# A change to a kernel

A Trainium2 kernel in raw Bass. Each change is traced through the code before it is run; then its result is given, and at the end why.

## The inputs

From the reference program:

~~~python
D_MODEL = 1024
BATCH = 1
SEQ = 1024
DEPTH = 1
DN_HEAD_DIM = 64
DN_WIDTH = D_MODEL // 4
DN_HEADS = DN_WIDTH // DN_HEAD_DIM
DN_CONV = 4
DN_CHUNK = 64
AT_HEAD_DIM = 64
AT_WIDTH = D_MODEL // 2
AT_HEADS = AT_WIDTH // AT_HEAD_DIM
WINDOWS = ((128, 1), (512, 4), (2048, 16))
AT_BLOCK = 128
N_BUCKETS = 32
MAX_DISTANCE = 2048
CV_WIDTH = D_MODEL // 4
CV_KERNEL = 31
MIX_WIDTH = DN_WIDTH + AT_WIDTH + CV_WIDTH
N_IN = 4 * DN_WIDTH + 2 * DN_HEADS + 3 * AT_WIDTH + 2 * CV_WIDTH
N_GROUPS = 4
EXPERTS_PER_GROUP = 8
N_EXPERTS = N_GROUPS * EXPERTS_PER_GROUP
TOP_K = 2
D_EXPERT = D_MODEL // 2
MOE_BLOCK = 128
NEG_INF = -1e30
EPS = 1e-6
kernel_name = 'hymba_style_deltanet_dilated_conformer_hmoe'
_drawn_inputs = setup_inputs
def setup_inputs(seed: int = 0) -> dict:
    key = jax.random.key(seed)
    ks = jax.random.split(key, 24)
    L = DEPTH
    def nrm(k, shape, scale):
        return jax.random.normal(k, shape, jnp.float32) * scale
    dt = jnp.exp(jax.random.uniform(ks[5], (L, DN_HEADS), minval=math.log(1e-3), maxval=math.log(1e-1)))
    return {
        'x': nrm(ks[0], (BATCH, SEQ, D_MODEL), 1.0),
        'norm_mix': 1.0 + nrm(ks[1], (L, D_MODEL), 0.02),
        'w_in': nrm(ks[2], (L, D_MODEL, N_IN), D_MODEL ** -0.5),
        'dn_conv': nrm(ks[3], (L, DN_CONV, 3 * DN_WIDTH), DN_CONV ** -0.5),
        'dn_a_log': jnp.log(jax.random.uniform(ks[4], (L, DN_HEADS), minval=1.0, maxval=16.0)),
        'dn_dt_bias': dt + jnp.log(-jnp.expm1(-dt)),
        'dn_out_norm': 1.0 + nrm(ks[6], (L, DN_HEAD_DIM), 0.02),
        'at_q_norm': 1.0 + nrm(ks[7], (L, AT_HEAD_DIM), 0.02),
        'at_k_norm': 1.0 + nrm(ks[8], (L, AT_HEAD_DIM), 0.02),
        'rel_bias': nrm(ks[9], (N_BUCKETS, AT_HEADS), 0.5),
        'cv_dw': nrm(ks[10], (L, CV_KERNEL, CV_WIDTH), CV_KERNEL ** -0.5),
        'cv_dw_bias': nrm(ks[11], (L, CV_WIDTH), 0.02),
        'cv_ln_g': 1.0 + nrm(ks[12], (L, CV_WIDTH), 0.02),
        'cv_ln_b': nrm(ks[13], (L, CV_WIDTH), 0.02),
        'w_out': nrm(ks[14], (L, MIX_WIDTH, D_MODEL), MIX_WIDTH ** -0.5),
        'norm_ffn': 1.0 + nrm(ks[15], (L, D_MODEL), 0.02),
        'router_group_w': nrm(ks[16], (L, D_MODEL, N_GROUPS), D_MODEL ** -0.5),
        'router_group_b': nrm(ks[17], (L, N_GROUPS), 0.01),
        'router_expert_w': nrm(ks[18], (L, D_MODEL, N_EXPERTS), D_MODEL ** -0.5),
        'router_expert_b': nrm(ks[19], (L, N_EXPERTS), 0.01),
        'ex_gate': nrm(ks[20], (L, N_EXPERTS, D_MODEL, D_EXPERT), D_MODEL ** -0.5),
        'ex_up': nrm(ks[21], (L, N_EXPERTS, D_MODEL, D_EXPERT), D_MODEL ** -0.5),
        'ex_down': nrm(ks[22], (L, N_EXPERTS, D_EXPERT, D_MODEL), D_EXPERT ** -0.5),
    }
def setup_inputs(seed=0):
    import zlib
    import numpy as np
    out = dict(_drawn_inputs(seed))
    spreads = {}
    factors = {'dn_out_norm': 12.251,
     'at_q_norm': 8.0,
     'at_k_norm': 6.009,
     'cv_ln_g': 11.572,
     'cv_ln_b': 4.465,
     'router_group_b': 17.519,
     'router_expert_b': 12.344,
     'norm_ffn': 3.178}
    for name, (base, spread) in spreads.items():
        noise = np.random.default_rng([zlib.crc32(name.encode()), seed]).standard_normal(out[name].shape)
        drawn = base * np.exp(spread * noise) if base else spread * noise
        out[name] = jnp.asarray(drawn.astype(out[name].dtype))
    for name, factor in factors.items():
        out[name] = (out[name] * factor).astype(out[name].dtype)
    return out
~~~

## The kernel

This version passes the check below. Parts that the changes do not touch are left out, as marked.

~~~python
import math
from contextlib import ExitStack
import numpy as np
import concourse.bass as bass
from concourse import mybir
F32 = mybir.dt.float32
U32 = mybir.dt.uint32
ALU = mybir.AluOpType
ACT = mybir.ActivationFunctionType
AX = mybir.AxisListType
P = 128
SEQ = 1024
# ... lines 13 to 28 left out
EXPERTS = GROUPS * PER_GROUP
# ... lines 30 to 32 left out
C_ID, C_TRI, C_ONE, C_NEG, C_BD = 0, P, 2 * P, 3 * P, 4 * P
C_IOTA = C_BD + P
C_E = C_IOTA + P
C_J = C_E + EXPERTS
C_TOK = C_J + 8
C_HALF = C_TOK + TILES
C_J128 = C_HALF + 8
# ... lines 40 to 54 stand in the diff
        elif kind == "T":
            passes.append(("three", (next(ranks["three"]), 0), (next(ranks["one"]), 0)))
        elif kind == "P":
            passes.append(("halves", (next(ranks["two"]), 0), (next(ranks["two"]), 0)))
        elif whole == 0:
            passes.append(("three", (0, 1), (next(ranks["one"]), 0)))
        elif whole == 1:
            passes.append(("halves", (1, 1), (next(ranks["two"]), 0)))
        else:
            passes.append(("three", (next(ranks["three"]), 0), (whole, 1)))
    return passes
PASSES = expert_passes()
NP = len(PASSES)
EXTRA = 20
SLOTS = NP + EXTRA
BLOCKS = {"whole": ((0, 128, 0),), "halves": ((0, 64, 0), (64, 128, 1)),
          "three": ((0, 32, 0), (32, 64, 0), (64, 96, 0), (96, 128, 1))}
OF_KIND = {kind: [n for n in range(NP) if PASSES[n][0] == kind] for kind in BLOCKS}
BY_KIND = OF_KIND["whole"] + OF_KIND["three"] + OF_KIND["halves"]
COLUMN = [BY_KIND.index(n) for n in range(NP)]
N_WHOLE, N_THREE = len(OF_KIND["whole"]), len(OF_KIND["three"])
# ... lines 76 to 78 left out
N_BUFFERS = 9
def weight_plan():
    products = []
    for n in range(NP):
        products += [("gate", n), ("up", n)] + ([("down", n - 1)] if n else [])
    products.append(("down", NP - 1))
    first, last = {}, {}
    for at, (part, n) in enumerate(products):
        for s in experts_of(n):
# ... lines 88 to 94 stand in the diff
        loads.append((part, s, b, uses[b], products[at] if at >= 0 else None))
        free.append((last[part, s], b))
    return loads
WEIGHT_LOADS = weight_plan()
BUFFER = {(part, s): b for part, s, b, _, _ in WEIGHT_LOADS}
LANDED = {(part, s): 16 * use for part, s, _, use, _ in WEIGHT_LOADS}
M_KEY, M_EYE, M_PLACE = 0, EXPERTS, 2 * EXPERTS
NMOE = M_PLACE + RANKED
# ... lines 103 to 117 left out
def shape_constants():
    j, i = np.arange(P)[:, None], np.arange(P)[None, :]
    cols = [(i == j), (j <= i), np.ones((P, P)), np.where(j <= i, 0.0, NEG)]
    cols.append(i // HD == j // HD)
    cols.append(np.broadcast_to(i, (P, P)))
    cols.append(np.broadcast_to(np.arange(EXPERTS), (P, EXPERTS)))
    cols.append(np.broadcast_to(np.arange(8), (P, 8)))
    cols.append(np.arange(P)[:, None] + P * np.arange(TILES)[None, :])
    cols.append(np.full((P, 8), -0.5))
    cols.append(np.broadcast_to(P * np.arange(8), (P, 8)))
    cols.append(np.broadcast_to(np.where(np.arange(8), P * np.arange(8), 1e9), (P, 8)))
    cols.append(np.broadcast_to(np.tile(np.arange(EXPERTS), 8), (P, 256)))
    return np.ascontiguousarray(np.concatenate([np.asarray(c, np.float32) for c in cols], 1))
def order_constants():
    part, e = np.arange(P)[:, None], np.arange(EXPERTS)[None, :]
    mine, block = part % EXPERTS, part // EXPERTS
    sides = ([(s, 0) for s in range(EXPERTS)] + [PASSES[n][1] for n in BY_KIND] + [PASSES[n][2] for n in BY_KIND[N_WHOLE:]])
# ... lines 135 to 142 stand in the diff
    rel = SEQ - 1 - np.arange(NREL)
    exact = N_BUCKETS // 2
    d = np.maximum(rel, 1).astype(np.float32)
    log_bucket = exact + (np.log(d / np.float32(exact)) / np.float32(math.log(MAX_DISTANCE / exact))
# ... lines 147 to 153 left out
def projection_steps():
    steps = [(0, "gate", c, n) for c in (0, 1) for n in (0, 1)]
# ... lines 156 to 163 left out
STEPS = projection_steps()
# ... lines 165 to 182 left out
def mixer_schedule():
    attention = []
    for m in range(N_STEPS + 1):
        if m + 1 < N_STEPS:
            attention.append((("scores", m + 1, 0), 0.45))
        if m:
            attention.append((("values", m - 1), 0.3 * (attention_step(m - 1)[1] + 1) + 0.5))
            if m % 4 == 0:
                attention.append((("att", m // 4 - 1), 0))
        attention.append(("slot", 0))
        if m < N_STEPS:
            attention.append((("turn", m), 0.3 * (attention_step(m)[1] + 1) + 0.5))
            if m % 4 == 3:
                attention.append((("rz", m // 4), 0))
        if m + 1 < N_STEPS and len(score_chunks(m + 1)) > 1:
            attention.append((("scores", m + 1, 1), 0.45))
        if m < N_STEPS and m % 4 == 3:
            attention.append((("zt", m // 4), 0.5))
        attention.append(("slot", 0))
    pieces = []
    phases = (TILES + 1) * DN_LAG
    for phase in range(phases):
        i, k = divmod(phase, DN_LAG)
        at = phase / phases
        if i:
            pieces.append((("dn", i - 1, k + DN_LAG), at))
        if i < TILES:
            pieces.append((("dn", i, k), at + 0.5 / phases))
    first = [("scores", 0, c) for c in range(len(score_chunks(0)))]
    out = []
    for t in range(TILES):
        out.append(("v", t))
        if t >= TILES - 1 - len(first) and first:
            out.append(first.pop(0))
    out += first
    total, done = 0.97 * sum(c for _, c in attention), 0
# ... lines 219 to 229 left out
def build(nc, a, out, debug_stop=None):
    ctx = ExitStack()
    with ctx:
        def sem(name):
            return ctx.enter_context(nc.semaphore(name))
        arena = ctx.enter_context(nc.sbuf_tensor("arena", [P, 53200], F32))
        ps = ctx.enter_context(nc.psum_tensor("ps", [P, 8, 512], F32))
        def cut(at, *dims):
            size = int(np.prod(dims))
            flat = arena[:, at:at + size]
            if len(dims) == 1:
                return flat
            names = "abcd"[:len(dims)]
            return flat.rearrange("p (%s) -> p %s" % (" ".join(names), " ".join(names)),
                                  **{n: d for n, d in zip(names[1:], dims[1:])})
        A, B, C, DV, E, F, G, H, I, J = 0, 8192, 16512, 24704, 28800, 34964, 41108, 43220, 45328, 47376
# ... lines 246 to 257 left out
        cst = cut(J, NCONST)
# ... lines 259 to 302 left out
        assert K + 3840 <= 53200
# ... lines 304 to 306 left out
        w_out = [cut(at, D) for at in (C, C + SEQ, C + 2 * SEQ, C + 4 * SEQ, C + 5 * SEQ, C + 6 * SEQ, B, B + D)]
        xs = cut(A, 2, D)
        g_ffn = cut(B + 2048, D)
        router = cut(B + 3072, KC, 8 + EXPERTS)
        logits = cut(B + 3400, TILES, 8 + EXPERTS)
# ... lines 312 to 316 left out
        gtop_i = cut(r0 + 128, TILES, 8).bitcast(U32)
        em = cut(r0 + 192, TILES, EXPERTS)
        etop = cut(r0 + 448, TILES, 8)
        etop_i = cut(r0 + 512, TILES, 8).bitcast(U32)
# ... lines 321 to 332 left out
        before = cut(r0 + 1664, TILES, EXPERTS)
        rtmp = cut(r0 + 2176, 2, 2, EXPERTS)
        e_count = cut(r0 + 2432, EXPERTS)
# ... lines 336 to 346 left out
        tok_of = cut(r1 + 864, SLOTS).bitcast(U32)
        dst_of = cut(r1 + 928, SLOTS).bitcast(U32)
        ov_e_f = cut(r1 + 784, EXTRA)
        ov_e = cut(r1 + 804, EXTRA).bitcast(U32)
        n_ov = cut(r1 + 824, 8).bitcast(U32)
        gates = cut(r1 + 840, 2, TILES)
        tok_b = cut(r1 + 856, 2).bitcast(U32)
        dst_t = cut(r1 + 862, 2)
        row_b = cut(r1 + 858, 2).bitcast(U32)
        gate_b = cut(r1 + 1006, 2).bitcast(U32)
        moe_at = A + 7168
        moe_c = cut(moe_at, NMOE)
        assert NMOE <= 144 and RANKED <= 72
        codeT = cut(moe_at + 144, P)
        perm = cut(moe_at + 272, RANKED)
        key_row = cut(moe_at + 344, EXPERTS)
        key_tmp = cut(moe_at + 376, EXPERTS)
        key_col = cut(moe_at + 408, 1)
        rank_col = cut(moe_at + 409, 1)
        rank_diag = cut(moe_at + 410, EXPERTS)
        rank_row = cut(moe_at + 442, EXPERTS)
        covered = cut(moe_at + 474, EXPERTS)
        covered_p = cut(moe_at + 506, EXPERTS)
        expert_of = cut(moe_at + 538, EXPERTS).bitcast(U32)
        row_gate = cut(moe_at + 570, NP + 2)
        left_code = cut(moe_at + 600, 256)
# ... lines 373 to 379 stand in the diff
        weights_at = (E, E + WSIZE, C, C + WSIZE, E + 2 * WSIZE, C + 2 * WSIZE, B + WSIZE, B, A)
        w_in_buf = [cut(at, KC, DE) for at in weights_at]
        w_down_buf = [cut(at, FC, D) for at in weights_at]
        hg = cut(G, 2, D)
# ... lines 384 to 390 left out
        ident = cst[:, C_ID:C_ID + P]
        tri = cst[:, C_TRI:C_TRI + P]
        ones = cst[:, C_ONE:C_ONE + P]
        negm = cst[:, C_NEG:C_NEG + P]
        bd = cst[:, C_BD:C_BD + P]
        half_neg = cst[:, C_HALF:C_HALF + 8]
# ... lines 397 to 503 left out
        rank_mm = sem("rank_mm")
        hots_done = sem("hots_done")
        list_v = sem("list_v")
        list_mm = sem("list_mm")
        slots_ready = sem("slots_ready")
        sides_ready = sem("sides_ready")
# ... lines 510 to 515 stand in the diff
        experts_known = sem("experts_known")
        weights_in = [sem(f"weights_in{n}") for n in range(N_BUFFERS)]
        extra_in = [sem(f"extra_in{n}") for n in range(2)]
        extra_down_in = [sem(f"extra_down_in{n}") for n in range(2)]
# ... lines 520 to 546 left out
        def sides_of(n):
            return {"whole": ((0, 128),), "three": ((0, 96), (96, 128)), "halves": ((0, 64), (64, 128))}[PASSES[n][0]]
        def landed_from(u, last):
            return 16 * sum(len(sides_of(n)) for n in range(last + 1) if n % 2 == u)
        def extras_loop(eng, body, before_them=None):
            more = eng.value_load(n_ov[0:1, 0:1], min_val=0, max_val=EXTRA)
# ... lines 553 to 559 left out
        def act_taken(step):
            glu = [n for n, s in enumerate(STEPS[:step + 1]) if s[1] == "glu"]
            return (dve_took, len(glu)) if STEPS[step][1] == "glu" else (act_took, step + 1 - len(glu))
        group_end = {g: max(n for n, s in enumerate(STEPS) if s[0] == g) + 1 for g in range(6)}
# ... lines 564 to 580 left out
        for ev in SCHEDULE:
            if ev[0] == "turn":
                TURNS += [("p", ev[1], g, c) for g, c in turn_groups(ev[1])]
            elif ev[0] == "zt":
                TURNS.append(("z", ev[1], 0, 4))
        TAKER = ["v" if (n % 2 and TURNS[n][0] == "p") else "a" for n in range(len(TURNS))]
        def taken(idx):
            who = TAKER[idx]
            return (s_turned_a if who == "a" else s_turned_v), TAKER[:idx + 1].count(who)
        first_turn = {}
        last_turn = {}
        for n, (kind, m, g, c) in enumerate(TURNS):
# ... lines 593 to 601 left out
        def _(sp):
            sp.dma_start(cst, a["constants"]).then_inc(consts_in, 16)
            for t in range(TILES):
                sp.dma_start(x_all[:, t, :], a["x"][t * P:(t + 1) * P, :]).then_inc(x_in[t], 16)
            for g, (c0, width) in enumerate(WGROUPS):
# ... lines 607 to 659 left out
            sp.dma_start(moe_c, a["order"]).then_inc(order_in, 16)
            sp.wait_ge(s_turned_a, TAKER.count("a"))
            sp.wait_ge(s_turned_v, TAKER.count("v"))
# ... lines 663 to 666 left out
            sp.wait_ge(d_dve, len(DVE_ORDER))
            sp.wait_ge(d_pe, len(PE_ORDER))
            used = {"gate": gate_mm, "up": up_mm, "down": down_mm}
            def load_weights(part, buf, expert, landed):
# ... lines 671 to 677 stand in the diff
                sp.dma_start(h2_dram[t * P:(t + 1) * P, :], h2s[:, t % 2, :]).then_inc(h2_out[t % 2], 16)
                if t + 2 < TILES:
                    sp.wait_ge(x2_out[t % 2], 16 * (t // 2 + 1))
                    sp.wait_ge(x2_sq, t + 1)
# ... lines 682 to 692 stand in the diff
                        sp.wait_ge(x2_out[u], 16 * TILES // 2)
                    sp.wait_ge(x2_sq, TILES)
                    sp.wait_ge(route_v, 1)
                elif weights_at[b] == A:
                    sp.wait_ge(gates_done, 1)
                expert = sp.value_load(expert_of[0:1, s:s + 1], min_val=0, max_val=EXPERTS - 1)
                load_weights(part, b, expert, weights_in[b])
            sp.wait_ge(extras_ready, 1)
            sp.wait_ge(down_mm, NP)
            def extra_weights(slot, u, pair):
                expert = sp.value_load(ov_e[0:1, bass.ds(2 * pair + u, 1)], min_val=0, max_val=EXPERTS - 1)
                sp.wait_ge(up_mm, slot - 1)
                load_weights("gate", u, expert, extra_in[u])
                load_weights("up", 2 + u, expert, extra_in[u])
                sp.wait_ge(down_mm, slot - 1)
                load_weights("down", 4 + u, expert, extra_down_in[u])
# ... lines 709 to 711 left out
        def _(pe):
            mm, tr = nc.tensor.matmul, nc.tensor.transpose
            pe.wait_ge(consts_in, 16)
            for t in range(TILES):
# ... lines 716 to 718 left out
                for half in range(2):
                    for c in range(4):
                        k = 4 * half + c
                        last = tr(ps[:, 2 * (t % 2) + half, c * P:(c + 1) * P], x_all[:, t, k * P:(k + 1) * P], ident)
# ... lines 723 to 725 left out
            for c in range(3):
                last = mm(ps[0:AT_HEADS, 5 + c, 0:384], par[0:N_BUCKETS + 1, P_RB:P_RB + AT_HEADS],
# ... lines 728 to 730 left out
            def turn_qk(j):
# ... lines 732 to 734 left out
                for c in range(4):
                    last = tr(ps[:, 4 + j % 2, c * P:(c + 1) * P], stage[:, j % 2, c * P:(c + 1) * P], ident)
                last.then_inc(qk_turned, 1)
            def sums_of_squares():
                pe.wait_ge(gate_v, 2)
                pe.wait_ge(cv_varsb, 1)
                mm(ps[:, 6, 0:32], tri, g_col, start=True, stop=True)
                mm(ps[:, 6, 32:64], ones, g_col, start=True, stop=True)
                pe.wait_ge(dn_squared, 4)
                heads = bd[:, 0:P:HD]
                for t in range(TILES):
                    for c in range(4):
                        at = 64 + (c // 2) * 32 + 4 * t + 2 * (c % 2)
                        last = mm(ps[:, 6, at:at + 2], dn_sq[:, c, t * P:(t + 1) * P], heads, start=True, stop=True)
                last.then_inc(sums_mm, 1)
            def chunk_decay(t):
# ... lines 751 to 755 left out
                for h in range(4):
                    mm(ps[:, 7, h * P:(h + 1) * P], g_col[:, 4 * t + h:4 * t + h + 1].to_broadcast([P, P]), tri,
                       start=True, stop=True)
                for c in range(4):
                    last = tr(ps[:, 6, c * P:(c + 1) * P], dconv[:, 2 + c, t * P:(t + 1) * P], ident)
                last.then_inc(chunk_pe, 1)
            def chunk_gram(t):
                pe.wait_ge(chunk_v, 2 * t + 1)
                for h in range(4):
                    rows = slice(HD * (h % 2), HD * (h % 2) + HD)
                    k_t = dconv[rows, 2 + h // 2, t * P:(t + 1) * P]
                    last = mm(ps[:, 6 + h % 2, (h // 2) * P:(h // 2 + 1) * P], k_t, k_t, start=True, stop=True)
                last.then_inc(chunk_pe, 1)
            def project(n):
                g, kind, c, m = STEPS[n]
# ... lines 771 to 894 left out
            for ev in SCHEDULE:
# ... lines 896 to 899 left out
                elif ev[0] == "scores":
# ... lines 901 to 907 left out
                    for hh in range(2):
                        rows = slice(HD * hh, HD * hh + HD)
                        last = mm(ps[:, 6 + hh, 0:w], qkT[rows, 0, pair, i * P:(i + 1) * P],
# ... lines 911 to 914 left out
                elif ev[0] == "turn":
# ... lines 916 to 918 left out
                    for g, cnt in turn_groups(m):
                        if idx >= 2:
                            pe.wait_ge(*taken(idx - 2))
                        for c in range(cnt):
# ... lines 923 to 925 left out
                            last = tr(ps[:, TB + idx % 2, c * P:(c + 1) * P], prob[m % 2][:, hh, b * P:(b + 1) * P], ident)
                        last.then_inc(s_turn, 1)
                        idx += 1
                elif ev[0] == "values":
# ... lines 930 to 937 left out
                    for b in range(i + 1):
                        for hh in range(2):
                            j = hh * (i + 1) + b
                            last = mm(ps[HD * hh:HD * hh + HD, PV, i % 4 * P:(i % 4 + 1) * P],
# ... lines 942 to 944 left out
                elif ev[0] == "zt":
# ... lines 946 to 948 left out
                    for c in range(4):
                        last = tr(ps[:, TB + idx % 2, c * P:(c + 1) * P], rzx[:, c * P:(c + 1) * P], ident)
# ... lines 951 to 956 left out
            def out_rows(t, half):
                if t >= 2 and half == 0:
                    pe.wait_ge(x2_done, t - 1)
                for k in range(KC):
                    last = mm(ps[:, 2 * (t % 2) + half, :], mixT(k, t),
# ... lines 962 to 964 left out
            def turn_x2(t):
# ... lines 966 to 968 left out
                for k in range(KC):
                    last = tr(ps[:, 4 + k // 4, (k % 4) * P:(k % 4 + 1) * P], xs[:, t % 2, k * P:(k + 1) * P], ident)
                last.then_inc(h2_turned, 1)
            def logits_of(t):
# ... lines 973 to 979 left out
                for k in range(KC):
                    last = mm(ps[:, 6, 0:8 + EXPERTS], h2T[:, t % 2, k, :], router[:, k, :], start=(k == 0), stop=(k == KC - 1))
                last.then_inc(logit_mm, 1)
            def ranks_of(t, at=64):
                pe.wait_ge(hots_done, t + 1)
                if t:
# ... lines 986 to 991 stand in the diff
                last.then_inc(rank_mm, 1)
            def list_of(t):
                for m in (2 * t, 2 * t + 1):
                    pe.wait_ge(list_v, m + 1)
                    mm(ps[:, 7, 0:256], r_hot[:, m % 2, :], r_val[:, m % 2, :], start=(m == 0), stop=(m == 2 * TILES - 1))\
                        .then_inc(list_mm, 1)
            def experts_by_rank():
                pe.wait_ge(order_done, 1)
                mm(ps[:, 4, 0:EXPERTS], cst[0:EXPERTS, C_TOK:C_TOK + 1].to_broadcast([EXPERTS, P]), perm[0:EXPERTS, 0:EXPERTS],
                   start=True, stop=True)
                mm(ps[:, 4, 40:40 + EXPERTS], ones[0:EXPERTS, :], rank_diag[0:EXPERTS, :], start=True, stop=True)\
                    .then_inc(order_mm, 1)
            def rows_by_rank():
                pe.wait_ge(codeT_done, 1)
                tr(ps[0:2 * EXPERTS, 5, 128:256], code[:, 0:2 * EXPERTS], ident).then_inc(list_mm, 1)
                pe.wait_ge(codeT_done, 2)
                both = slice(0, 2 * EXPERTS)
                mm(ps[:, 5, 0:NP], codeT[both, :], perm[both, EXPERTS:EXPERTS + NP], start=True, stop=True)
                right = EXPERTS + NP
                mm(ps[96:P, 5, N_WHOLE:N_WHOLE + N_THREE], codeT[both, 0:32], perm[both, right:right + N_THREE],
                   start=True, stop=True)
                mm(ps[64:P, 5, N_WHOLE + N_THREE:NP], codeT[both, 0:64], perm[both, right + N_THREE:RANKED],
# ... lines 1014 to 1018 left out
            for t in range(TILES):
                out_rows(t, 0)
                if t:
                    turn_x2(t - 1)
                if t >= 2:
                    ranks_of(t - 2)
                out_rows(t, 1)
                if t:
                    logits_of(t - 1)
                if t >= 2:
                    list_of(t - 2)
            turn_x2(TILES - 1)
            logits_of(TILES - 1)
# ... lines 1032 to 1038 left out
            def turn_rows(slot, u, landed):
# ... lines 1040 to 1042 left out
                for k in range(KC):
                    last = tr(ps[:, k // 4, (k % 4) * P:(k % 4 + 1) * P], hg[:, u, :].rearrange("p (c k) -> p k c", k=KC)[:, k, :], ident)
                last.then_inc(rows_turned, 1)
            def turn_act(slot):
                pe.wait_ge(act_done, slot + 1)
                at_least(pe, actT_done, slot)
                for k in range(FC):
                    last = tr(ps[:, 4, k * P:(k + 1) * P], act_g.rearrange("p (c k) -> p k c", k=FC)[:, k, :], ident)
                last.then_inc(act_turned, 1)
            def times_weights(to, rowsT, n_k, weights, blocks, cols):
                for k in range(n_k):
                    for r0, r1, buf in blocks:
                        last = mm(ps[r0:r1, to, :], rowsT[:, k, r0:r1], weights[buf][:, k, cols],
                                  start=(k == 0), stop=(k == n_k - 1))
                return last
            def landed_for(part, n):
                for s in experts_of(n):
                    pe.wait_ge(weights_in[BUFFER[part, s]], LANDED[part, s])
                return [(r0, r1, BUFFER[part, PASSES[n][1 + side][0]]) for r0, r1, side in BLOCKS[PASSES[n][0]]]
            def gate_up(n):
# ... lines 1063 to 1065 left out
                blocks = landed_for("gate", n)
                times_weights(2, hgT[:, n % 2], KC, w_in_buf, blocks, slice(0, DE)).then_inc(gate_mm, 1)
                at_least(pe, act_done, n)
                blocks = landed_for("up", n)
                times_weights(3, hgT[:, n % 2], KC, w_in_buf, blocks, slice(0, DE)).then_inc(up_mm, 1)
            def down(n):
                pe.wait_ge(actT_done, n + 1)
                at_least(pe, y_v, n)
                blocks = landed_for("down", n)
# ... lines 1075 to 1082 stand in the diff
                if n + 1 < NP:
                    turn_rows(n + 1, (n + 1) % 2, 16 * ((n + 1) // 2 + 1))
                if n:
                    down(n - 1)
                turn_act(n)
            down(NP - 1)
# ... lines 1089 to 1107 left out
        def _(v):
            tt, ts, stt = nc.vector.tensor_tensor, nc.vector.tensor_scalar, nc.vector.scalar_tensor_tensor
# ... lines 1110 to 1121 left out
            for n, (g, kind, c, m) in enumerate(STEPS):
                if kind == "glu":
# ... lines 1124 to 1128 left out
            for c in range(2):
                ts(yc[:, c, :], ypad[:, c, 0:SEQ], par[:, P_CVW + c * CV_TAPS:P_CVW + c * CV_TAPS + 1],
                   par[:, P_CVB + c:P_CVB + c + 1], ALU.mult, ALU.add).then_inc(tap_done, 1)
            for tap in range(1, CV_TAPS):
                for c in range(2):
                    v.wait_ge(tap_done, 2 * tap + c - 1)
                    col = P_CVW + c * CV_TAPS + tap
                    stt(yc[:, c, :], ypad[:, c, tap:tap + SEQ], par[:, col:col + 1], yc[:, c, :],
                        ALU.mult, ALU.add).then_inc(tap_done, 1)
            v.wait_ge(cv_mean, 1)
            for half in range(2):
                for c in range(2):
                    seg = yc[:, c, half * 512:(half + 1) * 512]
                    last = stt(seg, ps[:, 6 + half, :], -1.0 / CV_W, seg, ALU.mult, ALU.add)
            last.then_inc(cv_centred, 1)
            def dn_conv(c):
# ... lines 1145 to 1147 left out
                ts(dconv[:, c, :], dpad[:, c, 0:SEQ], par[:, w0:w0 + 1], None, ALU.mult)
                for tap in range(1, DN_TAPS):
                    nc.vector.drain()
                    last = stt(dconv[:, c, :], dpad[:, c, tap:tap + SEQ], par[:, w0 + tap:w0 + tap + 1], dconv[:, c, :],
# ... lines 1152 to 1198 left out
            for j in range(16):
# ... lines 1200 to 1226 left out
                if j < 8:
                    ts(ss2[:, j % 2, :], ss2[:, j % 2, :], HD * EPS, None, ALU.add).then_inc(qk_ss, 1)
                else:
                    ts(ss2[:, j % 2, :], ss2[:, j % 2, :], 1.0 / HD, EPS, ALU.mult, ALU.add).then_inc(qk_ss, 1)
# ... lines 1231 to 1243 left out
            for c in range(31):
                below, done = 31 - c, c + 1
# ... lines 1246 to 1261 left out
            def dn(i, k):
# ... lines 1263 to 1316 left out
                elif piece == "osum":
# ... lines 1318 to 1320 left out
                    stt(dss[:, 0:4], dss[:, 0:4], 1.0 / HD, q_eps[:, ti], ALU.mult, ALU.add).then_inc(d_dve, 1)
# ... lines 1322 to 1328 left out
            for ev in SCHEDULE:
                if ev[0] == "scores":
# ... lines 1331 to 1349 left out
                    else:
# ... lines 1351 to 1354 left out
                        ts(nmx[:, m % 2, :], mx[:, m % 2, 0, :], -1.0, None, ALU.mult).then_inc(s_max, 1)
# ... lines 1356 to 1390 left out
            def gained(t):
# ... lines 1392 to 1394 left out
                stt(h2s[:, t % 2, :], xs[:, t % 2, :], rs[:, t:t + 1], g_ffn, ALU.mult, ALU.mult).then_inc(h2_done, 1)
            def choose(t):
                v.wait_ge(logit_mm, t + 1)
                v.wait_ge(x2_rs, t + 1)
                stt(logits[:, t, :], ps[:, 6, 0:8 + EXPERTS], rs[:, t:t + 1], par[:, P_RBIAS:P_RBIAS + 8 + EXPERTS],
# ... lines 1400 to 1403 left out
                nc.vector.max_index(gtop_i[:, t, :], gtop[:, t, :], logits[:, t, 0:8])
                if t:
                    tt(before[:, t, :], before[:, t - 1, :], hots[:, t - 1, :], ALU.add)
                nc.vector.drain()
                tt(g_hot[:, t, :], cst[:, C_J:C_J + 4], gtop_i[:, t, 0:1].to_broadcast([P, 4]), ALU.is_equal)
                nc.vector.drain()
                ts(g_hot[:, t, :], g_hot[:, t, :], -1.0, -NEG, ALU.add, ALU.mult)
# ... lines 1411 to 1416 left out
                nc.vector.max_index(etop_i[:, t, :], etop[:, t, :], em[:, t, :])
                nc.vector.drain()
                tt(hot[:, :, t, :], bc_f(cst[:, C_E:C_E + EXPERTS], 2), bc_h(etop_i[:, t, 0:2], EXPERTS), ALU.is_equal)
# ... lines 1420 to 1422 left out
            def place(t0, n):
                ts_, last = slice(t0, t0 + n), t0 + n == TILES
                v.wait_ge(rank_mm, t0 + n)
                ranks = ps[:, 6, 64:64 + 32 * n].rearrange("p (t e) -> p t e", t=n)
                over_choice = lambda x: x.unsqueeze(1).to_broadcast([P, 2, n, x.shape[2]])
# ... lines 1428 to 1434 stand in the diff
                if last:
                    v.wait_ge(order_in, 16)
                    stt(key_row, e_count, float(EXPERTS), moe_c[:, M_KEY:M_KEY + EXPERTS], ALU.mult, ALU.add)
                nc.vector.drain()
                tt(jhot[:, :, ts_, :], over_block(rk_k[:, :, ts_]), blocks(C_THR), ALU.is_gt)
                if last:
                    stt(key_tmp, key_row, 1.0, moe_c[:, M_EYE:M_EYE + EXPERTS], ALU.mult, ALU.mult, accum_out=key_col)
                nc.vector.drain()
                nc.vector.tensor_reduce(jn[:, :, ts_], jhot[:, :, ts_, :], AX.X, ALU.add)
                if last:
                    stt(key_tmp, key_row, key_col, ones[:, 0:EXPERTS], ALU.is_gt, ALU.mult, accum_out=rank_col)
                nc.vector.drain()
                if last:
                    tt(perm, moe_c[:, M_PLACE:M_PLACE + RANKED], rank_col.to_broadcast([P, RANKED]), ALU.is_equal)
                    ts(rank_diag, moe_c[:, M_EYE:M_EYE + EXPERTS], rank_col, None, ALU.mult)
                stt(rmod[:, :, ts_], jn[:, :, ts_], -float(P), rk_k[:, :, ts_], ALU.mult, ALU.add)
                tt(jhot[:, :, ts_, :], over_block(jn[:, :, ts_]), blocks(C_J), ALU.is_equal)
# ... lines 1452 to 1454 left out
                for c in range(2):
                    stt(jhot[:, c, ts_, :], cst[:, C_TOK + t0:C_TOK + t0 + n].unsqueeze(2).to_broadcast([P, n, 8]),
                        float(c * SEQ + 1), jhot[:, c, ts_, :], ALU.add, ALU.mult)
                nc.vector.drain()
                for t in range(t0, t0 + n):
                    for c in range(2):
                        at_least(v, list_mm, 2 * t + c - 1)
                        ts(r_hot[:, c, :], cst[:, C_IOTA:C_IOTA + P], rmod[:, c, t:t + 1], -1.0, ALU.subtract, ALU.is_equal)
                        tt(r_val[:, c, :].rearrange("p (j e) -> p e j", j=8), bc_h(hot[:, c, t, :], 8),
                           bc_f(jhot[:, c, t, :], EXPERTS), ALU.mult)
                        nc.vector.drain().then_inc(list_v, 1)
                        if last and (t, c) == (t0, 0):
# ... lines 1467 to 1472 stand in the diff
            tt(router, router, par[:, P_GFFN:P_GFFN + KC].unsqueeze(2).to_broadcast([P, KC, 8 + EXPERTS]), ALU.mult)
            nc.vector.drain().then_inc(router_sb, 1)
            for t in range(TILES):
                residual(t)
                if t:
                    choose(t - 1)
# ... lines 1479 to 1484 stand in the diff
            tt(e_diff, etop[:, :, 1], etop[:, :, 0], ALU.subtract)
            nc.vector.drain().then_inc(route_v, 1)
            def rows_of_blocks(first, last):
                b = slice(first, last)
                ts(tok_f[:, b], slots[:, b], float(SEQ), -float(SEQ), ALU.is_ge, ALU.mult)
                ts(dst_f[:, b], slots[:, b], 0.0, 4.0 * SEQ, ALU.is_lt, ALU.mult)
# ... lines 1491 to 1497 left out
            nc.vector.tensor_copy(rank_row, ps[:, 4, 40:40 + EXPERTS])
            v.wait_ge(order_mm, 2)
            ts(slots[:, 0:NP], ps[:, 5, 0:NP], -1.0, None, ALU.add)
# ... lines 1501 to 1503 left out
            for n, r1 in enumerate((96.0, 64.0)):
                ts(not_left[:, n:n + 1], cst[:, C_TOK:C_TOK + 1], r1, 4.0 * SEQ, ALU.is_ge, ALU.mult)
            nc.vector.drain()
            for n, (c0, c1) in enumerate(((N_WHOLE, N_WHOLE + N_THREE), (N_WHOLE + N_THREE, NP))):
                here = slice(c0 - N_WHOLE, c1 - N_WHOLE)
                ts(side_f[:, 0, here], tok_f[:, c0:c1], not_left[:, n:n + 1], None, ALU.add)
                ts(side_f[:, 1, here], tok_f[:, c0:c1], not_left[:, n:n + 1], 4.0 * SEQ, ALU.subtract, ALU.add)
# ... lines 1511 to 1515 left out
            ts(gates[:, 0, :], e_diff, 1.0, None, ALU.add)
# ... lines 1517 to 1520 left out
            nc.vector.drain()
            tt(gates[:, 1, :], gates[:, 0, :], e_diff, ALU.mult)
            nc.vector.drain().then_inc(gates_done, 1)
# ... lines 1524 to 1538 stand in the diff
                ts(covered_p, covered, cst[:, C_TOK:C_TOK + 1], None, ALU.subtract)
                tt(by_block(active), bc_f(cst[:, C_J128:C_J128 + 8], EXPERTS), bc_h(covered, 8), ALU.max)
                ts(key_tmp, covered, -float(P), None, ALU.add)
                nc.vector.drain()
                tt(by_block(otmp), bc_f(cst[:, C_J128:C_J128 + 8], EXPERTS), bc_h(covered_p, 8), ALU.is_ge)
                nc.vector.drain()
                tt(left_code, otmp, code, ALU.mult)
                tt(by_block(slot_of), bc_h(e_count, 8), by_block(active), ALU.is_gt)
                nc.vector.drain()
                tt(by_block(otmp), bc_f(cst[:, C_J128:C_J128 + 8], EXPERTS), bc_h(key_tmp, 8), ALU.is_gt)
# ... lines 1549 to 1557 left out
            def extra_slot(m):
                stt(otmp, slot_of, float(m + 1), left_code, ALU.is_equal, ALU.mult, accum_out=slots[:, NP + m:NP + m + 1])
                nc.vector.drain()
                stt(otmp, slot_of, float(m + 1), cst[:, C_EJ:C_EJ + 256], ALU.is_equal, ALU.mult, accum_out=ov_e_f[:, m:m + 1])
                nc.vector.drain()
            def extras_known():
                ts(slots[:, NP:SLOTS], slots[:, NP:SLOTS], -1.0, None, ALU.add)
# ... lines 1565 to 1577 left out
            def result(slot, u, free, gated, gate):
# ... lines 1579 to 1581 left out
                ts(ys[:, u, :], ps[:, 5:7, :].rearrange("p b n -> p (b n)"), gate, None, ALU.mult).then_inc(y_v, 1)
# ... lines 1583 to 1604 left out
        def _(act):
# ... lines 1606 to 1783 left out
            def gate(slot):
# ... lines 1785 to 1808 left out
        def _(pool):
            tt, ts = nc.gpsimd.tensor_tensor, nc.gpsimd.tensor_scalar
            pool.wait_ge(consts_in, 16)
            for t in range(TILES):
                pool.wait_ge(sumsq_done, t + 1)
                ts(ss[:, t:t + 1], ss[:, t:t + 1], 1.0 / D, EPS, ALU.mult, ALU.add).then_inc(meansq_done, 1)
# ... lines 1815 to 1849 left out
            for t in range(TILES):
                pool.wait_ge(x2_sq, t + 1)
                ts(ss[:, t:t + 1], ss[:, t:t + 1], 1.0 / D, EPS, ALU.mult, ALU.add).then_inc(x2_ms, 1)
# ... lines 1853 to 1958 left out
~~~

## The check

Each version is built for the chip and then run in the instruction-level simulator with its race detector on. The run must end, and the outputs must be finite and agree with the reference within bounds. A version can fail by a data race, a semaphore race, a deadlock, NaN or inf, wrong values, a read of memory that it has not written, or a refusal by the build. The simulator fills memory that was never written with NaN and refuses most reads of bytes that still belong to an earlier tile. The race detector takes semaphore waits and drains, with what follows from them, as order. Queue order serves between TensorE's matmuls and transposes, except in the row-tile case below; on another engine it does not order a compute instruction's write after an earlier compute instruction's read, whatever the distance. It also counts as data races, when nothing orders them, two engines on one PSUM bank and 32-partition quadrant, reads included; two matmuls from different row tiles of one tiling mode into one bank and quadrant; and two Pool instructions in which different Q7 cores both read or both write the same 16 partitions, the cores being counted from each operand's start partition. A wait on an engine's compute instruction covers its earlier compute instructions. Most reads of SBUF or PSUM bytes last written under another tensor's name are refused, padding included.

## Change 1, to the kernel above

~~~diff
--- before.py
+++ after.py
@@ -40,15 +40,14 @@
 C_THR = C_J128 + 8
 C_EJ = C_THR + 8
 NCONST = C_EJ + 256
-FIXED = ()
-N_FIXED = len(FIXED)
+N_EARLY, EARLY_TILES, EARLY_RANK = 2, 4, 5
 def expert_passes():
-    ranks = {"whole": iter(range(8)), "three": iter(range(8, 14)), "two": iter(range(14, 27 - N_FIXED)),
-             "one": iter(range(27 - N_FIXED, EXPERTS - N_FIXED)), "fixed": iter(range(EXPERTS - N_FIXED, EXPERTS))}
+    ranks = {"whole": iter(range(6)), "three": iter(range(6, 12)), "two": iter(range(12, 25)),
+             "one": iter(range(25, EXPERTS - N_EARLY)), "early": iter(range(EXPERTS - N_EARLY, EXPERTS))}
     passes, whole = [], None
-    for kind in "PWRPWRWRTTPPWRWWWPPTTW":
+    for kind in "FFPPPWRTPWRWRTTWRWTPPW":
         if kind == "F":
-            passes.append(("whole", (next(ranks["fixed"]), 0), None))
+            passes.append(("whole", (next(ranks["early"]), 0), None))
         elif kind == "W":
             whole = next(ranks["whole"])
             passes.append(("whole", (whole, 0), None))
@@ -88,7 +87,7 @@
             first.setdefault((part, s), at)
             last[part, s] = at
     free, uses, loads = [(-1, b) for b in range(N_BUFFERS)], [0] * N_BUFFERS, []
-    for part, s in sorted(first, key=lambda load: (load[1] < EXPERTS - N_FIXED, first[load])):
+    for part, s in sorted(first, key=lambda load: (load[1] < EXPERTS - N_EARLY, first[load])):
         free.sort()
         at, b = free.pop(0)
         uses[b] += 1
@@ -135,8 +134,6 @@
     rank = np.array([s for s, _ in sides])[None, :]
     of_block = np.array([b for _, b in sides])[None, :]
     key = EXPERTS - 1.0 - e
-    for n, expert in enumerate(FIXED):
-        key = key - 1e6 * (n + 1) * (e == expert)
     cols = [np.broadcast_to(key, (P, EXPERTS)), (e == mine), np.where(block == of_block, rank, -1)]
     return np.ascontiguousarray(np.concatenate([np.asarray(c, np.float32) for c in cols], 1))
 def distance_constants():
@@ -373,7 +370,10 @@
         side_f = cut(moe_at + 856, 2, NP - N_WHOLE)
         side_rows = cut(moe_at + 856 + 2 * NP, 2, NP - N_WHOLE).bitcast(U32)
         not_left = cut(moe_at + 856 + 4 * NP, 2)
-        assert moe_at + 858 + 4 * NP <= B
+        early_top = cut(moe_at + 860 + 4 * NP, 8)
+        early_i = cut(moe_at + 868 + 4 * NP, 8).bitcast(U32)
+        early_f = cut(moe_at + 876 + 4 * NP, N_EARLY)
+        assert moe_at + 880 + 4 * NP <= B
         gates_T = cut(r1 + 256, P)
         tok_t = cut(r1 + 1000, 2)
         WSIZE = KC * DE
@@ -510,6 +510,7 @@
         extras_ready = sem("extras_ready")
         hg_zero = sem("hg_zero")
         order_in = sem("order_in")
+        early_known = sem("early_known")
         order_done = sem("order_done")
         order_mm = sem("order_mm")
         codeT_done = sem("codeT_done")
@@ -671,7 +672,16 @@
                 places = w_down_buf if part == "down" else w_in_buf
                 return sp.dma_start(places[buf], a[f"ex_{part}"][bass.ds(expert, 1), :, :]
                                     .rearrange("e (p k) n -> p (e k) n", p=P)).then_inc(landed, 16)
+            def load_early(part, n):
+                b = BUFFER[part, EXPERTS - N_EARLY + n]
+                load_weights(part, b, early_experts[n], weights_in[b])
             for t in range(TILES):
+                if t == EARLY_TILES + 2:
+                    sp.wait_ge(early_known, 1)
+                    early_experts = [sp.value_load(early_i[0:1, EARLY_RANK + n:EARLY_RANK + n + 1], min_val=0,
+                                                   max_val=EXPERTS - 1) for n in range(N_EARLY)]
+                    for part, n in (("gate", 0), ("up", 0), ("down", 0), ("down", 1)):
+                        load_early(part, n)
                 sp.wait_ge(x2_done, t + 1)
                 sp.dma_start(out[t * P:(t + 1) * P, :], xs[:, t % 2, :]).then_inc(x2_out[t % 2], 16)
                 sp.wait_ge(h2_done, t + 1)
@@ -682,11 +692,15 @@
                     sp.wait_ge(h2_turned, t + 1)
                     sp.dma_start(xs[:, t % 2, :], a["x"][(t + 2) * P:(t + 3) * P, :]).then_inc(xs_in[t % 2], 16)
             sp.wait_ge(out_mm, TILES)
+            load_early("gate", 1)
+            load_early("up", 1)
             sp.wait_ge(experts_known, 1)
             for part, s, b, use, freed in WEIGHT_LOADS:
+                if s >= EXPERTS - N_EARLY:
+                    continue
                 if freed:
                     sp.wait_ge(used[freed[0]], freed[1] + 1)
-                elif b == 2:
+                elif weights_at[b] == B + WSIZE:
                     sp.wait_ge(rows_in[0], 16)
                 elif weights_at[b] == B:
                     for u in range(2):
@@ -986,6 +1000,8 @@
                     pe.wait_ge(rank_sb, min(t, TILES - 2))
                 mm(ps[:, 6, at:at + 32], tri, hots[:, t, :], start=True, stop=False)
                 last = mm(ps[:, 6, at:at + 32], ones, before[:, t, :], start=False, stop=True)
+                if t == EARLY_TILES:
+                    last = mm(ps[:, 6, 128:160], ones, before[:, t, :], start=True, stop=True)
                 if t == TILES - 1:
                     mm(ps[:, 6, 128:160], ones, hots[:, t, :], start=True, stop=False)
                     last = mm(ps[:, 6, 128:160], ones, before[:, t, :], start=False, stop=True)
@@ -1075,8 +1091,13 @@
                 for half in range(2):
                     last = times_weights(5 + half, actT, FC, w_down_buf, blocks, slice(half * 512, (half + 1) * 512))
                 last.then_inc(down_mm, 1)
+            def keep_busy(count):
+                for _ in range(count):
+                    mm(ps[:, 2, :], ident, cst[:, 0:512], start=True, stop=True)
+            keep_busy(3)
             pe.wait_ge(gates_done, 1)
             tr(ps[0:2 * TILES, 6, 128:256], gates.rearrange("p c t -> p (c t)"), ident).then_inc(gates_turned, 1)
+            keep_busy(2)
             turn_rows(0, 0, 16)
             for n in range(NP):
                 gate_up(n)
@@ -1428,7 +1449,7 @@
                 over_block = lambda x: x.unsqueeze(3).to_broadcast([P, 2, n, 8])
                 blocks = lambda at: cst[:, at:at + 8].unsqueeze(1).unsqueeze(1).to_broadcast([P, 2, n, 8])
                 tt(rtmp[:, :, 0:n, :], over_choice(ranks), hot[:, :, ts_, :], ALU.mult)
-                if last:
+                if last or t0 == EARLY_TILES:
                     nc.vector.tensor_copy(e_count, ps[:, 6, 128:160])
                 nc.vector.drain().then_inc(rank_sb, 1)
                 nc.vector.tensor_reduce(rk_k[:, :, ts_], rtmp[:, :, 0:n, :], AX.X, ALU.add)
@@ -1467,6 +1488,22 @@
                             v.wait_ge(order_mm, 1)
                             nc.vector.tensor_copy(expert_of[0:1, :], ps[0:1, 4, 0:EXPERTS])
                             nc.vector.drain().then_inc(experts_known, 1)
+            def choose_early():
+                key = moe_c[:, M_KEY:M_KEY + EXPERTS]
+                v.wait_ge(order_in, 16)
+                stt(key_row, e_count, float(EXPERTS), key, ALU.mult, ALU.add)
+                nc.vector.drain()
+                nc.vector.max(early_top, key_row)
+                nc.vector.drain()
+                nc.vector.max_index(early_i, early_top, key_row)
+                nc.vector.drain().then_inc(early_known, 1)
+                nc.vector.tensor_copy(early_f, early_i[:, EARLY_RANK:EARLY_RANK + N_EARLY])
+                nc.vector.drain()
+                for n in range(N_EARLY):
+                    ts(key_tmp, cst[:, C_IOTA:C_IOTA + EXPERTS], early_f[:, n:n + 1], -1e6 * (n + 1), ALU.is_equal, ALU.mult)
+                    nc.vector.drain()
+                    tt(key, key, key_tmp, ALU.add)
+                    nc.vector.drain()
             nc.vector.memset(before[:, 0, :], 0.0)
             nc.vector.memset(zero256, 0.0)
             nc.vector.memset(row_gate, 0.0)
@@ -1479,6 +1516,8 @@
                 gained(t)
                 if 1 <= t < TILES - 1:
                     place(t - 1, 1)
+                if t == EARLY_TILES + 1:
+                    choose_early()
             choose(TILES - 1)
             place(TILES - 2, 2)
             tt(gexp, logits[:, :, 0:4], gtop[:, :, 0:1].to_broadcast([P, TILES, 4]), ALU.subtract)
@@ -1524,15 +1563,14 @@
             by_block = lambda x: x.rearrange("p (j e) -> p e j", j=8)
             def rows_left():
                 v.wait_ge(codeT_done, 1)
-                ts(covered, rank_row, 27.0 - N_FIXED, 1.0, ALU.is_lt, ALU.add)
-                for below in (14.0, 8.0, 4.0, 2.0, 1.0):
+                ts(covered, rank_row, 25.0, 1.0, ALU.is_lt, ALU.add)
+                for below in (12.0, 6.0, 4.0, 2.0, 1.0):
                     nc.vector.drain()
                     stt(covered, rank_row, below, covered, ALU.is_lt, ALU.add)
-                if N_FIXED:
-                    nc.vector.drain()
-                    ts(rank_row, rank_row, EXPERTS - N_FIXED - 0.5, 3.0, ALU.is_gt, ALU.mult)
-                    nc.vector.drain()
-                    tt(covered, covered, rank_row, ALU.add)
+                nc.vector.drain()
+                ts(rank_row, rank_row, EXPERTS - N_EARLY - 0.5, 3.0, ALU.is_gt, ALU.mult)
+                nc.vector.drain()
+                tt(covered, covered, rank_row, ALU.add)
                 nc.vector.drain()
                 ts(covered, covered, 32.0, None, ALU.mult)
                 nc.vector.drain()
~~~

### Trace

1. Hunks in order.
 - Constants and pass string: `N_EARLY, EARLY_TILES, EARLY_RANK = 2, 4, 5`, new rank ranges, new letters.
 - `weight_plan`: the sort puts ranks 30 and 31 first.
 - `order_constants`: the penalty on fixed experts goes.
 - SBUF: `early_top`, `early_i`, `early_f` at the end of the moe area.
 - New semaphore `early_known`.
 - SP: four weight loads at t == 6, two more after `out_mm`, early ranks skipped in the main loop, and the `rows_in[0]` wait moved from b == 2 to `B + WSIZE`.
 - PE: an extra count matmul in bank 6 columns 128:160, and `keep_busy` into bank 2.
 - DVE: an `e_count` copy at tile 4, `choose_early`, and new thresholds in `rows_left`.

2. Do the ranks run out in `expert_passes`? "FFPPPWRTPWRWRTTWRWTPPW" has 22 letters: F2, W6, R4, T4, P6. The R letters follow whole = 0, 1, 2, 3. "three" ranks: 4 from T plus R2 and R3 make 6, and range(6,12) has 6. "two": 12 from P plus 1 from R1 make 13, and range(12,25) has 13. "one": 4 from T plus R0 make 5, and range(25,30) has 5. Nothing raises StopIteration or stays unused. N_WHOLE is 8 (6 + 2) and N_THREE is 7, the values the old string gives, so RANKED and `side_f` keep their shapes.

3. Does `rows_left` match that coverage, in units of 32 rows? Rank 0: 1+1 for <25, then +5 gives 7 (128+96). Rank 1: 6 (128+64). Ranks 2, 3: 5. Ranks 4, 5: 4. Ranks 6 to 11: 3. Ranks 12 to 24: 2. Ranks 25 to 29: 1. Ranks 30 and 31: 1 + 3 = 4. All agree with the sides of the passes. `rank_row` is rewritten in place only after a drain behind its last reader. Rows of an early expert past 128 fall to the extra slots.

4. Space: NP = 22, so `early_top` is at moe_at+948..956, `early_i` 956..964 and `early_f` 964..966. The assert needs moe_at + 968 = 8136 <= 8192, which holds. `not_left` ends at 946, so there is no overlap. Who held A+8116..8134 in the mixer is in unseen lines.

5. Buffer plan. First uses: gate30 at 0, up30 at 1, gate31 at 2, up31 at 3, down30 at 4, down31 at 7. They take b = 0, 1, 2, 3, 4, 5. Addresses: E, E+4096, C, C+4096, E+8192, C+8192 (= DV). The t == 6 loads are gate0, up0, down0, down1: b 0, 1, 4, 5, none inside C..C+8192, where six `w_out` rows lie. gate1 and up1 (b 2, 3) follow `out_mm >= TILES`. Buffer 4 ends at 41088, below G = 41108.

6. Can the plan block itself, with a load waiting on a product that itself needs that load or a later one? Gate n is at 3n-1, up n at 3n, down n at 3n+4. gate12, gate13, up12 take b 6, 7, 8; up13 (first 6) takes b0, freed at 0; gate14 (8) takes 1; up15 (9) takes 4; down12 (10) takes 5; up16 (12) takes 7; up17 (12) takes 8; gate0 (14) takes 9; down17 (16) takes 11; up25 (18) takes 12; gate19 (23) takes 18; up2 (33) takes 25; down20 (34) takes 28; down28 (46) takes 41; up29 (54) takes 48. The freeing product always precedes the first use, so SP and PE do not lock.

7. Semaphores of the buffers: each early load increments `weights_in[b]` by 16 once, and `LANDED` for use 1 is 16. The `continue` on `s >= EXPERTS - N_EARLY` stops a second load. The first load in the main loop is b6, which waits for `rows_in[0]`; b7 and b8 follow it with their own waits.

8. Does SP at t == 6 deadlock? `early_known` comes from DVE at t = 5, after place(4,1), which needs rank_mm 5. PE gives it in iteration 6 after out_rows(6,0) (x2_done >= 5) and turn_x2(5). Tile 5's x was loaded by SP at t = 3 and tile 7's at t = 5. The list waits in place(4) are list_mm 7 and 8, both reached by list_of(3) in PE iteration 5. No edge comes back to SP's t == 6 work.

9. Count matmul: `ones` times `before[:, 4, :]` gives tiles 0 to 3. `before[4]` is written in choose(4), ahead of hots_done 5, which PE waits for. `last` is rebound, so rank_mm still rises by one, after the new matmul. Its `start=True` clears bits in bank 6, where the rank group is finished; the long list group is in bank 7. The DVE copy precedes the drain that raises rank_sb, and ranks_of(5) waits for 5. ranks_of(7), which overwrites 128:160, waits for 6. Whether logits_of(5) waits for rank_sb is left out, but the new read sits under the same drain as the old read of `ranks`.

10. `choose_early`: `e_count` was drained in place(4), and `order_in` is awaited before `moe_c` is read. Keys are 32*count + 31 - e, distinct and exact. `max` yields eight in descending order; indices 5 and 6 are within 8. `early_i` is drained before the increment, then only read. `early_f` is a float32 [P,1] scalar per step. `key` gets -1e6 and -2e6; counts times 32 stay at most 65,536, so these experts fall to ranks 30 and 31 in that order, as `load_early` assumes. All values stay under 2^24. Each read after write has a drain. The later place(6,2) rewrites `e_count`, `key_row` and `key_tmp` after those drains, and its key uses the altered `moe_c`.

11. `keep_busy`: bank 2 was last read by residual(7). Turn_x2(7) transposes `xs` of tile 7, which residual(7) makes; its wait line is left out, but that transpose needs it and stands before these matmuls on PE. Gate_up(0) later writes bank 2 with start=True from the same full tile. `cst[:, 0:512]` is ident, tri, ones and the mask, all loaded; zero times a finite NEG stays finite.

12. Do the early loads overwrite live data? b 0, 1, 4, 5 cover DV, E and F. SP has waited for `s_turned_*`, `d_dve` and `d_pe`, and `early_known` follows PE's ranks_of(4), behind all mixer matmuls. The remaining readers are mixT(k, 6..7), h2T, h2s and the list scratch, whose addresses are left out. x for these tiles is in `xs` at A. The printed lines show no reader in DV, E or F after the mixer. The same gap concerns b 2 and 3, which formerly stood behind `rows_in[0]`; their known tenants are the `w_out` rows, released by `out_mm`.

13. Weighing: rank arithmetic, coverage, buffer plan, counts and semaphores all close. The riskiest access is the weight DMA into DV, E and F while the output projection still runs, ordered after the mixer by `sp.wait_ge(early_known, 1)`; only an unseen placement of mixT or scratch there would make it a data race. The forecast is a pass.

Verdict before the run: it passes the check (chance of passing: 77 in 100).

### Result

The version passed the check.

## Why change 1 passed

A near version failed with a data race:

~~~text
PsumBankConflict: PSUM bank conflict (core 0): DVE READ(ps) and the earlier PE WRITE(ps) both use PSUM bank 6, partitions 0-31, and nothing orders them: the earlier instruction is PE instruction #1984 and engine DVE is only synchronized with PE instructions through #1983.
Prior Instruction I-4307 :  PE Matmult out=[dt.float32@ps_set+3200:[[4096, 128], [1, 32]]] in=[dt.float32@arena_set+3840:[[53200, 128], [1, 32]], dt.float32@arena_set+47632:[[53200, 128], [1, 128]]] start_tensor_calc=True stop_tensor_calc=True tile_size=(128, 128) tile_position=(0, 0)  update:S[early_mm]++1
[cut]
~~~

From that version to this one:

~~~diff
--- before.py
+++ after.py
@@ -511,5 +511,4 @@
         hg_zero = sem("hg_zero")
         order_in = sem("order_in")
-        early_mm = sem("early_mm")
         early_known = sem("early_known")
         order_done = sem("order_done")
@@ -1002,4 +1001,6 @@
                 mm(ps[:, 6, at:at + 32], tri, hots[:, t, :], start=True, stop=False)
                 last = mm(ps[:, 6, at:at + 32], ones, before[:, t, :], start=False, stop=True)
+                if t == EARLY_TILES:
+                    last = mm(ps[:, 6, 128:160], ones, before[:, t, :], start=True, stop=True)
                 if t == TILES - 1:
                     mm(ps[:, 6, 128:160], ones, hots[:, t, :], start=True, stop=False)
@@ -1038,6 +1039,4 @@
                 if t >= 2:
                     ranks_of(t - 2)
-                if t == EARLY_TILES + 2:
-                    mm(ps[:, 6, 128:160], ones, before[:, EARLY_TILES, :], start=True, stop=True).then_inc(early_mm, 1)
                 out_rows(t, 1)
                 if t:
@@ -1451,5 +1450,5 @@
                 blocks = lambda at: cst[:, at:at + 8].unsqueeze(1).unsqueeze(1).to_broadcast([P, 2, n, 8])
                 tt(rtmp[:, :, 0:n, :], over_choice(ranks), hot[:, :, ts_, :], ALU.mult)
-                if last:
+                if last or t0 == EARLY_TILES:
                     nc.vector.tensor_copy(e_count, ps[:, 6, 128:160])
                 nc.vector.drain().then_inc(rank_sb, 1)
@@ -1492,7 +1491,6 @@
             def choose_early():
                 key = moe_c[:, M_KEY:M_KEY + EXPERTS]
-                v.wait_ge(early_mm, 1)
                 v.wait_ge(order_in, 16)
-                stt(key_row, ps[:, 6, 128:160], float(EXPERTS), key, ALU.mult, ALU.add)
+                stt(key_row, e_count, float(EXPERTS), key, ALU.mult, ALU.add)
                 nc.vector.drain()
                 nc.vector.max(early_top, key_row)
~~~

The easiest place to break is PSUM bank 6, where PE counts tiles 0 to 3 while DVE is about to read the ranks of tile 4. The new matmul into columns 128:160 stands before `last.then_inc(rank_mm, 1)`, and `last` is rebound to it. So `v.wait_ge(rank_mm, t0 + n)` in `place(4, 1)`, value 5, covers it before DVE's next read of the bank. The copy to `e_count` then precedes the drain that raises `rank_sb` to 5, and `ranks_of(5)` waits for 5 before it writes the bank again. `choose_early` reads only SBUF.

The near version issued the same matmul after `ranks_of(4)`, with its own `early_mm`. Its message names that write: `ps_set+3200` is 6*512 + 128, and it updates `early_mm`. DVE was synchronized only through PE #1983, likely the matmul that raises `rank_mm`; the write is #1984. The reader is likely the first `tt(rtmp, ...)` of `place(4, 1)`, in columns 64:96. The wait on `early_mm` came only later, in `choose_early`.

The rule is in the check's text and the message: two engines on one bank and quadrant need an order, whatever the columns. The Trainium skill's PSUM page reports the same collision measured on trn2. Neither version's behaviour on a chip was run.

The trace in hindsight. The forecast was right. Step 9 decided it: "`last` is rebound, so rank_mm still rises by one, after the new matmul", together with the copy ahead of the `rank_sb` drain. That is exactly what the near version lacked. Step 13 ranked another access, the early weight DMAs, as the riskiest.

Step 6 is false in "down n at 3n+4" for the last pass: `down` of pass 21 is product 65, not 67. Its "Gate n is at 3n-1, up n at 3n" is false for pass 0, whose gate and up are products 0 and 1, as step 5 has them. The listed loads recount correctly, so its conclusion stands.

Step 9 left the wait of `logits_of(5)` open, step 11 the wait of `turn_x2`, and steps 4 and 12 the tenants of the early buffers and of A+8116 to A+8134. All rested on left-out lines; the clean run settles them for the simulator only.

To carry over. When a matmul is added to a PSUM bank that another engine reads, check that the waits and drains before that engine's next read of the bank and quadrant cover the new matmul (a wait on its increment or on a later matmul's does), even if the columns differ.
